# A change to a kernel

A Trainium2 kernel in raw Bass. Each change is traced through the code before it is run; then its result is given, and at the end why.

## The inputs

From the reference program:

~~~python
D_MODEL = 1024
BATCH = 1
SEQ = 256
DEPTH = 2
HEAD_DIM = 64
ROPE_DIM = HEAD_DIM // 4
ROPE_THETA = 500000.0
NORM_EPS = 1e-6
Q_BLOCK = 128
D_FF = 4 * D_MODEL
A_HEADS = 8
A_NOPE = HEAD_DIM - ROPE_DIM
A_KV_RANK = 256
IDX_HEADS = 8
IDX_DIM = 64
TOPK_MAX = 256
B_HEADS = 8
C_HEADS = 16
C_KV_GROUPS = 2
C_HPG = C_HEADS // C_KV_GROUPS
CMP_LEN = 32
CMP_STRIDE = 16
CMP_HIDDEN = 2 * HEAD_DIM
SEL_LEN = 64
SEL_N_MAX = 16
WINDOW = 512
N_BRANCH = 3
FORCE_SCORE = 1e4
AB_WIDTHS = (A_HEADS * HEAD_DIM, A_KV_RANK, ROPE_DIM, IDX_HEADS * IDX_DIM, IDX_DIM, IDX_HEADS,
             B_HEADS * HEAD_DIM, B_HEADS * HEAD_DIM, B_HEADS * HEAD_DIM, B_HEADS)
AB_IN = sum(AB_WIDTHS)
C_WIDTHS = (C_HEADS * HEAD_DIM,) + (C_KV_GROUPS * HEAD_DIM,) * 6 + (C_HEADS * N_BRANCH,)
C_IN = sum(C_WIDTHS)
MIX_WIDTH_AB = (A_HEADS + B_HEADS) * HEAD_DIM
MIX_WIDTH_C = C_HEADS * HEAD_DIM
N_EVEN = (DEPTH + 1) // 2
N_ODD = DEPTH // 2
DEPTH_2 = 1
N_MIXERS = 2
EXPAND = 2
EPS = 1e-6
def setup_inputs(seed=0):
    out = dict(first_inputs(seed))
    for name, value in second_inputs(seed + 1).items():
        if name != "x":
            out[name + "_2"] = value
    return out
def setup_inputs(seed=0):
    import zlib
    import numpy as np
    out = dict(_drawn_inputs(seed))
    spreads = {}
    factors = {'a_kv_norm': 8.0,
     'a_kidx_norm': 3.246,
     'c_b_gate': 4.165,
     'c_pe_k': 21.963,
     'c_pe_v': 8.0,
     'l0_norm_g_2': 3.899,
     'l0_q_norm_g_2': 8.0,
     'l0_k_norm_g_2': 8.0,
     'l0_lam_q1_2': 8.0,
     'l0_lam_k1_2': 8.0,
     'l0_lam_q2_2': 32.544,
     'l0_lam_k2_2': 26.04,
     'l0_head_norm_g_2': 23.799}
    for name, (base, spread) in spreads.items():
        noise = np.random.default_rng([zlib.crc32(name.encode()), seed]).standard_normal(out[name].shape)
        drawn = base * np.exp(spread * noise) if base else spread * noise
        out[name] = __import__('jax').numpy.asarray(drawn.astype(out[name].dtype))
    for name, factor in factors.items():
        out[name] = (out[name] * factor).astype(out[name].dtype)
    return out
~~~

## The kernel

This version passes the check below. Parts that the changes do not touch are left out, as marked.

~~~python
from contextlib import ExitStack
import numpy as np
import concourse.bass as bass
from concourse import mybir
F32 = mybir.dt.float32
F32R = mybir.dt.float32r
ALU = mybir.AluOpType
ACT = mybir.ActivationFunctionType
AX = mybir.AxisListType
P = 128
SEQ = 256
T = SEQ // P
# ... lines 13 to 33 left out
(CKC, CVC, CGL, CQ, CKS, CKW, CVS, CVW, C_IN) = np.cumsum((0,) + C_W).tolist()
# ... lines 35 to 48 left out
LEAD = 3
GW = 512
# ... lines 51 to 58 left out
U_CK = U_CMP + 4
U_CQ2 = U_CK + 4
# ... lines 61 to 68 left out
G_AB, G_KV, G_ABO, G_C, G_CO, G_L = 0, 6, 8, 10, 14, 16
def left(g):
    return g - min(max(g - G_ABO, 0), 2) - min(max(g - G_CO, 0), 2)
# ... lines 72 to 109 left out
        seen = ends[None, :] <= tok[:, None]
# ... lines 111 to 119 left out
        self.eng, self.sem, self.n = eng, sem, 0
# ... lines 121 to 125 left out
def at(n, i=None, per=0):
    return n if i is None else i * per + n
def cnt(step, per, n):
    i, before = step
    return at(before * per + n, i, per)
def program(nc, x, stream, consts_d, cols_d, rows_d, out):
    with ExitStack() as ctx:
        def sb(name, shape, dt=F32):
            return ctx.enter_context(nc.sbuf_tensor(name, shape, dt))
        def sem(name):
            return ctx.enter_context(nc.semaphore(name))
# ... lines 137 to 142 left out
        Y = sb("Y", [P, T, AB_IN])
        QK = sb("QK", [P, 21, SEQ])
# ... lines 145 to 158 left out
        idr = sb("idr", [P, P], F32R)
        mskr = sb("mskr", [P, 2, P], F32R)
# ... lines 161 to 164 left out
        st = sb("st", [P, 160])
        mx = sb("mx", [P, 64, T])
        nb = sb("nb", [P, 64, T])
# ... lines 168 to 177 left out
        pair = [ctx.enter_context(nc.psum_tensor(f"pair{i}", [P, 512], F32)) for i in range(2)]
# ... lines 179 to 187 left out
        sq_done, rstd_done = sem("sq_done"), sem("rstd_done")
        ev_act, ev_dve = sem("ev_act"), sem("ev_dve")
        half_summed = sem("half_summed")
        z_turned, z_act, z_dve = sem("z_turned"), sem("z_act"), sem("z_dve")
        relu_done, sqr_done = sem("relu_done"), sem("sqr_done")
        hid_hi, hid_lo = sem("hid_hi"), sem("hid_lo")
        act_c, dve_c, pool_c = sem("act_c"), sem("dve_c"), sem("pool_c")
        roped = sem("roped")
        a_stat, a_rstd = sem("a_stat"), sem("a_rstd")
# ... lines 197 to 202 stand in the diff
        c_cf, c_scaled, c_added = sem("c_cf"), sem("c_scaled"), sem("c_added")
        q_roped, dve_mid = sem("q_roped"), sem("dve_mid")
        idx_scored, idx_relu, idx_sum = sem("idx_scored"), sem("idx_relu"), sem("idx_sum")
        scored, masked, negated, exped = sem("scored"), sem("masked"), sem("negated"), sem("exped")
# ... lines 207 to 227 left out
        def heads_of(ap, n):
            return ap.rearrange("p t (h d) -> p t h d", h=n)
# ... lines 230 to 236 left out
        def mm3(out_, ah, al, bh, bl, start, stop_):
            nc.tensor.matmul(out_, ah, bh, start=start, stop=False, skip_group_check=True)
            nc.tensor.matmul(out_, ah, bl, start=False, stop=False, skip_group_check=True)
            return nc.tensor.matmul(out_, al, bh, start=False, stop=stop_, skip_group_check=True)
        def pe_group(pe, g, u0, n, w, k0=0, block_b=None, i=None, free=None, after=None):
            for uu in range(n):
# ... lines 243 to 246 left out
                elif uu == 0 and g >= 2:
                    pe.wait_ge(ev_act, left(g - 1))
                    pe.wait_ge(ev_dve, left(g - 1))
                if block_b is not None:
                    pe.wait_ge(lo_out, 4 * block_b + uu + 1)
                for kk in range(2):
                    k = k0 + 2 * uu + kk
                    for t in range(T):
                        ts = slice(t * P, (t + 1) * P)
                        ws = slice(kk * GW, kk * GW + w)
# ... lines 257 to 262 left out
        def pe_turn_block(pe, b, src, ccs=range(4)):
            for cc in ccs:
# ... lines 265 to 267 left out
                for c in range(2):
                    for t in range(T):
                        f = (2 * cc + c) * P
                        last = nc.tensor.transpose(pair[q % 2][:, c * SEQ + t * P:c * SEQ + (t + 1) * P],
                                                   src[:, t, f:f + P], ident)
                last.then_inc(turned, 1)
        def pe_turn_z(pe, z, blocks, bank=None):
# ... lines 275 to 279 left out
            last.then_inc(z_turned, 1)
        def pe_scores(m, qi, ki, half, keys=None, moff=0):
            b = slice(64 * half, 64 * half + 64)
            for t, k0, nk in TK:
                last = nc.tensor.matmul(pair[m % 2][:, k0:k0 + nk], QK[b, qi, t * P:(t + 1) * P],
                                        QK[b, ki, 0:nk], start=True, stop=keys is None,
                                        skip_group_check=True)
# ... lines 287 to 303 left out
        def act_split(act, u, i=None):
# ... lines 305 to 307 left out
            nc.scalar.activation(wh[:, u % SPLIT, :], raw[:, u % RAW, :], ACT.Copy).then_inc(w_hi, 1)
# ... lines 309 to 312 left out
        def act_turn_block(act, b, gain=None, ccs=range(4), k0=0):
            for cc in ccs:
# ... lines 315 to 317 left out
                src = pair[q % 2][:, :].rearrange("p (c s) -> p c s", c=2)
                if gain is None:
                    last = nc.scalar.activation(dst, src, ACT.Copy)
                else:
                    for c in range(2):
                        last = nc.scalar.activation(dst[:, c, :], src[:, c, :], ACT.Copy,
                                                    scale=col[:, gain + 2 * cc + c:gain + 2 * cc + c + 1])
                last.then_inc(hi_out, 1)
        def dve_turn_block(dve, b, gain=None, ccs=range(4), k0=0):
            for cc in ccs:
# ... lines 328 to 331 left out
                src = pair[q % 2][:, :].rearrange("p (c s) -> p c s", c=2)
# ... lines 333 to 349 left out
        def evac(eng, g, u_end, t, dst, scale, w, i=None, view=None):
# ... lines 351 to 354 left out
            if t == 0:
                nc.scalar.activation(dst, src, ACT.Copy, scale=scale[:, 0:1]).then_inc(ev_act, 1)
            else:
                nc.vector.tensor_scalar(dst, src, scale[:, 1:2], None, ALU.mult).then_inc(ev_dve, 1)
        def rope(eng, chain, ap, heads, tmp, done=None):
            x1, x2 = ap[:, :, :, 0:HALF], ap[:, :, :, HALF:ROPE]
            c, s = rope_tab(C_COS, heads), rope_tab(C_SIN, heads)
            n = T * heads * HALF
            tv = [tmp[:, k * n:(k + 1) * n].rearrange("p (t h d) -> p t h d", t=T, h=heads)
                  for k in range(4)]
            chain.link(*[eng.tensor_tensor(tv[k], a, b, ALU.mult)
                         for k, (a, b) in enumerate(((x1, c), (x2, s), (x2, c), (x1, s)))])
            both = [eng.tensor_tensor(x1, tv[0], tv[1], ALU.subtract),
                    eng.tensor_tensor(x2, tv[2], tv[3], ALU.add)]
            if done is None:
                chain.link(*both)
            else:
                for ins in both:
                    ins.then_inc(done, 1)
# ... lines 374 to 381 left out
                     + [[ka[:, t, 2 * i:2 * i + 2, :].rearrange("p h d -> p (h d)") for t in range(T)]
                        for i in range(4)])
        Z_AB = 0
        EARLY = {(1, 1): 0, (1, 3): 1, (2, 1): 2, (2, 3): 3, (4, 2): 4, (4, 3): 5, (5, 2): 6, (5, 3): 7}
# ... lines 386 to 392 stand in the diff
        NZ_C = (len(c_blocks) + 1) // 2
        Z_L = Z_C + NZ_C
        def z_out(z, n, dst, scale=None, bank=None):
            bank = pair[z % 2] if bank is None else bank
            d, s = dst.rearrange("p c s -> p (c s)"), bank[:, 0:n * SEQ]
            if z % 2 == 0:
                ins = nc.scalar.activation(d, s, ACT.Copy, scale=1.0 if scale is None else scale)
            elif scale is None:
                ins = nc.vector.tensor_copy(d, s)
            else:
                ins = nc.vector.tensor_scalar(d, s, scale, None, ALU.mult)
            ins.then_inc((z_act, z_dve)[z % 2], 1)
        def z_free(eng, z):
            if z >= 2:
                eng.wait_ge((z_act, z_dve)[z % 2], z // 2)
# ... lines 408 to 416 left out
        vaf = va[:, :, :].rearrange("p t d -> p (t d)")
        xw = vaf[:, 0:2 * NJ * CG * N_CMP]
        xw_h = xh[:, KD:KD + 4, :].rearrange("p c s -> p (c s)")[:, 0:2 * NJ * CG * N_CMP]
        xw_l = xl[:, KD:KD + 4, :].rearrange("p c s -> p (c s)")[:, 0:2 * NJ * CG * N_CMP]
        pc = vaf[:, 0:T * C_HEADS * N_CMP]
        pct = vaf[0:HPG * N_CMP, 512:1024]
# ... lines 423 to 430 left out
        def spare(j):
            return (QK[:, 8 + 4 * j:12 + 4 * j, :].rearrange("p c s -> p (c s)")
# ... lines 433 to 445 left out
        def map_of(m):
            if m < 8:
                return (B_QB + m // 2, B_KB + m // 2, m % 2,
                        lambda s: Y[:, s, BV + HD * m:BV + HD * (m + 1)])
            if m < 16:
                i = m - 8
                return B_QA + i // 2, B_KA + i // 2, i % 2, lambda s: va[:, s, HD * i:HD * (i + 1)]
# ... lines 453 to 458 stand in the diff
        def c_pt(st, a):
            return pt[:, a, :] if st % 2 == 0 else (abias, work)[a][:, :]
        def c_mix(st):
            return hr[:, st % 2, :].rearrange("p (a t d) -> p a t d", a=2, t=T)
        def c_stat(tile, st):
            return tile[:, 16 + 2 * st:18 + 2 * st, :]
# ... lines 465 to 491 left out
        def _(pe):
            mm = nc.tensor.matmul
# ... lines 494 to 498 left out
            def keep_clock(bank, n):
                for _ in range(n):
                    mm(bank[:, :], zero[:, 0:P], zero[:, :], start=True, stop=True, skip_group_check=True)
            def maps(ms, fill, extra=None, between=None):
                n0, n1 = ms[0], ms[-1] + 1
                keep_clock(pair[0], BURST)
                for m in range(n0, n1 + 3):
                    if m < n1:
# ... lines 507 to 509 left out
                        keep_clock(pair[m % 2], fill.get(m, 4))
# ... lines 511 to 526 left out
            def output_and_turn(g, u0, b, h0):
                pe_group(pe, g, u0, 4, GW, block_b=b)
# ... lines 529 to 535 left out
            def mlp(f0, u0, b):
                for k in range(4):
                    mm(acc[k][:, :], zero[0:1, 0:P], zero[0:1, :], start=True, stop=False,
                       skip_group_check=True)
# ... lines 540 to 573 left out
            def turn_latent():
                pe.wait_ge(ev_act, 3)
                pe.wait_ge(ev_dve, 3)
# ... lines 577 to 582 left out
            def forget_sums():
# ... lines 584 to 591 left out
                mm(misc[0:8, 384:512], lsg[:, 1, :], tri, start=False, stop=True,
                   skip_group_check=True).then_inc(pe_prep, 1)
            for g in range(6):
                def turn_early(uu, g=g):
# ... lines 596 to 602 left out
                    if j < 4:
                        pe.wait_ge(ev_act, j // 2 + 1)
                        pe.wait_ge(ev_dve, j // 2 + 1)
                    if j == 4:
                        pe.wait_ge(roped, 4)
                    if j == 6:
                        pe.wait_ge(q_roped, 2)
# ... lines 610 to 615 left out
            def ab_ready(j):
                if j == 8:
                    pe.wait_ge(dve_prep, 3)
                    pe.wait_ge(ev_act, left(G_KV + 2))
                    pe.wait_ge(ev_dve, left(G_KV + 2))
                    pe.wait_ge(roped, 4)
            blocks(Z_AB, ab_blocks, range(8, NZ_AB), ab_ready)
            pe.wait_ge(z_act, (Z_C + 1) // 2)
            pe.wait_ge(z_dve, Z_C // 2)
            for y in range(IDX_HEADS):
                if y >= 2:
                    pe.wait_ge(idx_relu, y - 1)
                b = slice(64 * (y % 2), 64 * (y % 2) + 64)
                for t, k0, nk in TK:
                    last = mm(pair[y % 2][:, k0:k0 + nk], QK[b, B_QI + y // 2, t * P:(t + 1) * P],
                              QK[b, B_KI, 0:nk], start=True, stop=True, skip_group_check=True)
# ... lines 632 to 655 left out
            pe_group(pe, G_C, U_C, 4, CQ, block_b=3)
            pe_group(pe, G_C + 1, U_CQ, 4, GW, after=turn_compress)
            def query_blocks(j):
                pe.wait_ge(q_roped, 4)
                blocks(Z_C, c_blocks, (j,), lambda j: None)
            pe.wait_ge(dve_prep, 7)
            for k in range(4):
# ... lines 663 to 665 left out
                for j in range(8):
                    ws = slice(j * P, (j + 1) * P)
                    c0 = (kv * NJ + uu * 8 + j) * CG * N_CMP
                    cs = slice(c0, c0 + CG * N_CMP)
# ... lines 670 to 675 left out
            def compressed(uu):
# ... lines 677 to 683 left out
                if uu == 2:
                    pe.wait_ge(dve_prep, 9)
                    for g in range(CG):
                        gs = slice(g * N_CMP, (g + 1) * N_CMP)
                        mm(misc[64 * g:64 * g + 64, 320:320 + N_CMP], col[:, W2K:W2K + HD], gk[:, gs],
                           start=True, stop=True, skip_group_check=True)
                    mm(misc[0:HPG * N_CMP, 336:336 + HD], gvr, col[:, W2V:W2V + HD],
                       start=True, stop=True, skip_group_check=True).then_inc(pe_prep, 1)
# ... lines 692 to 708 stand in the diff
                pb = probs[:, st % 2, :]
                for k, c0 in enumerate((a * P, 2 * P + a * SEQ, 3 * P + a * SEQ)):
                    last = nc.tensor.transpose(ptp[:, k * P:(k + 1) * P], pb[:, c0:c0 + P], ident)
                last.then_inc(s_turned, 1)
# ... lines 713 to 721 left out
            def c_iter(it):
                if 0 <= it - 2 < STEPS_C:
                    c_turn(it - 2, 0)
                if it < STEPS_C:
                    if it == 8:
                        pe.wait_ge(z_act, 8)
                        pe.wait_ge(z_dve, 8)
                    c_scores(it)
                if 0 <= it - 2 < STEPS_C:
                    c_turn(it - 2, 1)
                if 0 <= it - 3 < STEPS_C:
                    c_pv(it - 3)
                if it == 3:
                    pe.wait_ge(q_roped, 6)
                    for j in (3, 4):
                        pe_turn_z(pe, Z_C + j, c_blocks[2 * j:2 * j + 2], acc[j - 1])
                if it in (4, 5):
                    t = it - 4
                    if t == 0:
                        pe.wait_ge(z_act, 8)
                        pe.wait_ge(z_dve, 8)
                        pe.wait_ge(dve_prep, 10)
                    for i in range(HPG):
                        c0 = (t * HPG + i) * CG * N_CMP
                        last = mm(acc[2][:, c0:c0 + CG * N_CMP], QK[:, B_Q + i, t * P:(t + 1) * P],
                                  kct[:, :], start=True, stop=True, skip_group_check=True)
# ... lines 748 to 755 left out
                for at_it, t, half in ((9, 0, 1), (9, 1, 1), (12, 0, 0), (13, 1, 0)):
                    if it == at_it:
# ... lines 758 to 762 left out
                        mm(acc[2 + t][:, :], pct[:, k * P:(k + 1) * P], vcb[:, :],
                           start=True, stop=True, skip_group_check=True).then_inc(pe_prep, 1)
            def first_steps(uu):
                if uu == 0:
                    pe.wait_ge(k_roped, 4)
                    blocks(Z_C, c_blocks, (2,), lambda j: None)
                if uu == 2:
# ... lines 770 to 775 stand in the diff
            pe_group(pe, G_C + 3, U_CQ2, 4, GW, after=first_steps)
            for it in range(2, STEPS_C + 3):
                c_iter(it)
            pe.wait_ge(c_added, STEPS_C)
            pe.wait_ge(dve_prep, 14)
            pe_turn_block(pe, 4, o_tok)
            output_and_turn(G_CO, U_CO, 4, H_M0)
# ... lines 783 to 786 left out
            E0 = left(G_L)
            def attend(u, step):
                for hd in range(HPS):
                    if u == 2 * hd:
                        if hd == 0:
                            pe.wait_ge(z_act, cnt(step, 2, Z_L // 2 + 2))
                            pe.wait_ge(z_dve, cnt(step, 2, Z_L // 2 + 2))
# ... lines 794 to 801 left out
                    if u == 2 * hd + 6:
                        pe.wait_ge(l_w_out, cnt(step, HPS, HPS + hd + 1))
                        pe.wait_ge(l_o_done, cnt(step, HPS, HPS + hd))
                        v0 = 2 * GW + VDIM * hd
                        pe_pv(misc, pt[:, hd % 2, :],
                              lambda c: Y[:, c, v0:v0 + VDIM], VDIM).then_inc(l_pv_done, 1)
                if u == 14:
                    pe.wait_ge(l_o_done, cnt(step, HPS, 2 * HPS))
                    pe.wait_ge(masked, cnt(step, 8, 24))
                    for cc in range(2):
                        for c in range(2):
                            for t in range(T):
                                f = (2 * cc + c) * P
                                last = nc.tensor.transpose(
                                    pair[cc][:, c * SEQ + t * P:c * SEQ + (t + 1) * P],
                                    o_tok[:, t, f:f + P], ident)
                        last.then_inc(l_o_turned, 1)
            def project(step, base, behind=None):
                for j in range(4):
                    def free(j=j):
                        if step[0] is not None or j > 1:
                            pe.wait_ge(ev_act, cnt(step, 4, E0 + j - 1))
                            pe.wait_ge(ev_dve, cnt(step, 4, E0 + j - 1))
                        if step[0] is not None and j < 2:
                            pe.wait_ge(h_done, cnt(step, 4, H_F - 6 + 2 * j))
                    pe_group(pe, j, base + 4 * j, 4, GW, i=step[0], free=free,
                             block_b=6 if step[0] is None and j == 0 else None,
                             after=None if behind is None else lambda uu, j=j: attend(4 * j + uu, behind))
            def head_blocks(step, js):
                pe.wait_ge(l_normed, cnt(step, 1, 1))
                for j in js:
                    if j < 2:
                        pe.wait_ge(l_o_lo, cnt(step, 2, 2))
                    else:
                        pe.wait_ge((z_act, z_dve)[j % 2], cnt(step, 2, (Z_L + j) // 2))
                    src = (j // 2) * GW + (j % 2) * 2 * P
                    pe_turn_z(pe, Z_L + j, [tiles_of(Y, src), tiles_of(Y, src + P)])
            def output(step, base, groups, after=None):
                for half in range(2):
                    def free(half=half):
                        if half == 0:
                            pe.wait_ge(l_o_lo, cnt(step, 2, 4))
                        pe.wait_ge(ev_act, cnt(step, 4, E0 + groups - 1 + half))
                        pe.wait_ge(ev_dve, cnt(step, 4, E0 + groups - 1 + half))
                    pe_group(pe, half, base + 16 + 2 * half, 2, GW, k0=KD, i=step[0], free=free,
# ... lines 847 to 858 left out
        def _(act):
            s_ = nc.scalar
            s_.dma_start(ident, consts_d[:, 0:P]).then_inc(id_in, 16)
            s_.dma_start(col[:, :], cols_d).then_inc(id_in, 16)
            def split(u, i=None):
                act_split(act, u, i)
# ... lines 865 to 868 left out
            def maps(ms, between=None):
                n0, n1 = ms[0], ms[-1] + 1
                for m in range(n0, n1 + 2):
# ... lines 872 to 881 left out
                    if j >= n0 and j % 2 == 1:
# ... lines 883 to 885 left out
                        s_.activation(pt[:, 1, :], ptp[:, 0:KEYS], ACT.Copy).then_inc(p_out[1], 1)
# ... lines 887 to 894 left out
            def mlp(f0, u0):
                def relu(f, u_end, i=None):
# ... lines 897 to 899 left out
                    s_.activation(hr[:, f % 2, :], (ptp, misc)[f % 2][:, 0:SEQ], ACT.Relu).then_inc(relu_done, 1)
                def high(f, u_free, i=None):
                    act.wait_ge(sqr_done, at(f0 + f + 1, i, TPP))
                    act.wait_ge(w_used, at(u_free, i, UPS))
                    s_.activation(hh[:, f % 2, :], hq[:, f % 2, :], ACT.Copy).then_inc(hid_hi, 1)
# ... lines 905 to 926 left out
            for g in range(6):
# ... lines 928 to 933 left out
                else:
                    for uu in range(4):
                        split(4 * g + uu + LEAD)
                        if g == 3 and uu == 0:
                            act.wait_ge(ev_act, 3)
                            act.wait_ge(ev_dve, 3)
                            for t in range(T):
                                s_.activation(hr[:, t, 0:KV_RANK], Y[:, t, ACKV:ACKV + KV_RANK], ACT.Square,
                                              accum_out=ss(S_CKV)[:, t:t + 1])
                            for t in range(T):
                                last = s_.activation(sm[:, t, 0:HD], Y[:, t, AKI:AKI + HD], ACT.Square,
                                                     accum_out=ss(S_KI)[:, t:t + 1])
                            last.then_inc(a_stat, 1)
                        if g == 3 and uu == 2:
                            act.wait_ge(c_turned, 1)
                            for c in range(2):
                                last = s_.activation(xh[:, KD + c, :], ptp[:, c * SEQ:(c + 1) * SEQ], ACT.Copy,
# ... lines 951 to 953 left out
                            s_.activation(fe, fe, ACT.Exp, scale=-1.0).then_inc(act_c, 1)
                            act.wait_ge(act_c, 1)
                            s_.activation(fe, fe, ACT.Ln, bias=1.0).then_inc(act_prep, 1)
                        z = {(1, 2): 0, (2, 2): 2, (4, 3): 4, (5, 3): 6}.get((g, uu))
                        if z is not None:
                            act.wait_ge(z_turned, z + 1)
                            z_out(z, 2, QK[:, 2 * z:2 * z + 2, :])
                    evac(act, g, 4 * g + 4, 0, Y[:, 0, g * GW:g * GW + w], rr(N_A0), w)
# ... lines 962 to 965 left out
            for z in range(8, NZ_AB, 2):
                n = min(2, len(ab_blocks) - 2 * z)
                act.wait_ge(z_turned, z + 1)
                z_out(z, n, QK[:, 2 * z:2 * z + n, :])
            for y in range(IDX_HEADS):
# ... lines 971 to 973 left out
                s_.activation(sm[:, y % 2, :], pair[y % 2][:, 0:KEYS], ACT.Relu).then_inc(idx_relu, 1)
# ... lines 975 to 980 left out
            s_.activation(sml[:, 300:302], sml[:, 300:302], ACT.Exp).then_inc(lam_done, 1)
# ... lines 982 to 986 left out
            evac(act, G_C, U_C + 4, 0, Y[:, 0, 0:CQ], rr(N_A1), CQ)
            split(U_CQ + LEAD)
            act.wait_ge(dve_prep, 5)
            s_.activation(gate, gate, ACT.Tanh, scale=0.5).then_inc(act_prep, 1)
# ... lines 991 to 993 left out
            s_.activation(xw_h[:, :], xw[:, :], ACT.Copy).then_inc(act_prep, 1)
            split(U_CQ + 3 + LEAD)
            evac(act, G_C + 1, U_CQ + 4, 0, Y[:, 0, CQ:CQ + GW], rr(N_A1), GW)
            for uu in range(4):
                split(U_CMP + uu + LEAD)
            act.wait_ge(z_turned, Z_C + 2)
            z_out(Z_C + 1, 2, QK[:, 2:4, :], SCALE)
            split(U_CK + LEAD)
            act.wait_ge(dve_mid, 2)
            s_.activation(gy, gy, ACT.Tanh, scale=0.7978845608028654).then_inc(act_prep, 1)
# ... lines 1004 to 1010 stand in the diff
                if 0 <= st < STEPS_C:
                    act.wait_ge(s_turned, 2 * st + 1)
                    if st >= 2:
                        act.wait_ge(c_mixed, st - 1)
# ... lines 1015 to 1032 stand in the diff
                    act.wait_ge(z_turned, Z_C + 4)
                    z_out(Z_C + 3, 2, QK[:, 4:6, :], SCALE, acc[2])
                if it == 7:
                    act.wait_ge(dve_mid, 3)
                    s_.activation(pc[:, :], pc[:, :], ACT.Exp).then_inc(act_prep, 1)
                if it == 10:
                    for t in range(T):
                        act.wait_ge(pe_prep, 7 + t)
                        s_.activation(o_tok[:, t, 512:1024], acc[2 + t][:, :], ACT.Copy).then_inc(o_seeded, 1)
# ... lines 1042 to 1053 left out
            E0 = left(G_L)
            def attend(u, step):
                for hd in range(HPS):
                    if u == 2 * hd + 2:
                        for a in range(2):
# ... lines 1059 to 1061 left out
                            for t, k0, nk in TK:
                                last = s_.activation(prob(hd, a)[:, k0:k0 + nk], sm[:, a, k0:k0 + nk], ACT.Exp,
                                                     bias=nb[:, m, t:t + 1], scale=L_SCALE,
                                                     accum_out=su[:, m, t:t + 1])
                            last.then_inc(exped, 1)
                    if u == 2 * hd + 7:
                        act.wait_ge(l_pv_done, cnt(step, HPS, hd + 1))
                        for t in range(T):
                            o0 = t * VDIM
                            last = s_.activation(hr[:, hd % 2, o0:o0 + VDIM], misc[:, o0:o0 + VDIM],
                                                 ACT.Square, accum_out=o_ss(hd)[:, t:t + 1])
                        last.then_inc(l_o_squared, 1)
                if u == 15:
                    for cc in range(2):
                        act.wait_ge(l_o_turned, cnt(step, 2, cc + 1))
                        s_.activation(xh[:, KD + 2 * cc:KD + 2 * cc + 2, :].rearrange("p c s -> p (c s)"),
                                      pair[cc][:, :], ACT.Copy).then_inc(l_o_hi, 1)
            def project(u, step, base):
                if u in (3, 7, 13, 15):
# ... lines 1081 to 1085 left out
                    evac(act, j, base + 4 * j + 4, 0, Y[:, 0, j * GW:(j + 1) * GW], rr(N_L), GW, step[0])
                slots = (4, 8) if step[0] is None else (5, 10)
                if u in slots:
                    j = slots.index(u)
                    act.wait_ge(ev_act, cnt(step, 4, E0 + j + 1))
                    act.wait_ge(ev_dve, cnt(step, 4, E0 + j + 1))
                    s_.activation(spare(j), Y[:, :, j * GW:(j + 1) * GW], ACT.Square).then_inc(l_squared, 1)
                if u == 16:
                    act.wait_ge(ev_act, cnt(step, 4, E0 + 4))
                    act.wait_ge(ev_dve, cnt(step, 4, E0 + 4))
                    s_.activation(spare(2), Y[:, :, 3 * GW:4 * GW], ACT.Tanh, scale=0.5).then_inc(l_z_tanh, 1)
                if u in (17, 19):
                    j = u - 17
                    act.wait_ge(z_turned, cnt(step, 4, Z_L + j + 1))
                    z_out(j, 2, QK[:, 2 * j:2 * j + 2, :], col[:, (GQ, GK)[j // 2]:(GQ, GK)[j // 2] + 1])
# ... lines 1101 to 1116 left out
        def _(pool):
            g = nc.gpsimd
            pc_ = Chain(pool, pool_c)
# ... lines 1120 to 1126 left out
            def residual_rstd(n, count):
                pool.wait_ge(sq_done, count)
                pool_rsqrt(rr(n), ss(n), D, pc_.link).then_inc(rstd_done, 1)
            def mlp_rstd(n, count):
                pool.wait_ge(sq_done, count)
                pc_.link(pool_rsqrt(rr(n), ss(n), D, pc_.link))
# ... lines 1133 to 1147 left out
            pool.wait_ge(ev_act, 3)
            pool.wait_ge(ev_dve, 3)
            tmp = hq[:, :, :].rearrange("p a s -> p (a s)")
            rope(g, pc_, Y[:, :, AKR:AKR + HD].unsqueeze(2), 1, tmp)
# ... lines 1152 to 1155 left out
            pc_.link(pool_rsqrt(rr(S_CKV), ss(S_CKV), KV_RANK, pc_.link))
            pool_rsqrt(rr(S_KI), ss(S_KI), HD, pc_.link).then_inc(a_rstd, 1)
            pool.wait_ge(ev_act, 4)
            pool.wait_ge(ev_dve, 4)
            rope(g, pc_, heads_of(Y[:, :, AQI:AQI + 512], 8), 8, tmp, roped)
            for m in AB_MAPS:
                pool.wait_ge(exped, m + 1)
                g.tensor_tensor(cf[:, m, :], su[:, m, :], mone[:, :], ALU.pow).then_inc(cf_done, 1)
# ... lines 1164 to 1169 stand in the diff
                if c0 == CVC:
                    pool.wait_ge(ev_act, left(G_C + 1))
                    pool.wait_ge(ev_dve, left(G_C + 1))
                else:
                    pool.wait_ge(k_roped, 2)
                for t in range(T):
                    v = Y[:, t, c0:c0 + P].rearrange("p (g d) -> p g d", g=CG)
                    g.tensor_copy(dst[:, t].rearrange("p (g a) d -> p g a d", g=CG),
# ... lines 1178 to 1183 stand in the diff
                                             mone[:, 0:1].unsqueeze(2).broadcast_to([P, 2, T]), ALU.pow))
                    g.tensor_tensor(c_stat(cf, it), c_stat(rs, it),
                                    gate_t[:, :, 1:3, it].rearrange("p t b -> p b t"), ALU.mult).then_inc(c_cf, 1)
                st = it - 3
                if st >= 0:
# ... lines 1189 to 1192 left out
                    pc_.link(g.tensor_tensor(tsum, c_mix(st)[:, 0], c_mix(st)[:, 1], ALU.add))
# ... lines 1194 to 1199 left out
            pc_.link(pool_rsqrt(rr(N_L), ss(N_L), D, pc_.link))
# ... lines 1201 to 1206 left out
            def norm(step):
                pool.wait_ge(l_rsqrt, cnt(step, 2, 2))
                for t in range(T):
                    v = Y[:, t, 0:2 * GW].rearrange("p (h d) -> p h d", d=HD)
# ... lines 1211 to 1257 left out
        def _(dve):
            v_ = nc.vector
            ch = Chain(dve, dve_c)
            def split(u, i=None):
                dve_split(dve, u, i)
# ... lines 1263 to 1274 left out
            def mask_max(m, bias, cq=None, step=(None, 0)):
# ... lines 1276 to 1286 left out
                if cq is None:
                    v_.tensor_scalar(nb[:, m, :], mx[:, m, :], -(SCALE if m < 16 else L_SCALE), None, ALU.mult).then_inc(negated, 1)
                else:
                    ch.link(v_.scalar_tensor_tensor(out=fm[:, m, :], in0=mx[:, m, :], scalar=SCALE, in1=cq,
                                                    op0=ALU.mult, op1=ALU.add))
                    v_.tensor_tensor(nb[:, m, :], cq, fm[:, m, :], ALU.subtract).then_inc(negated, 1)
# ... lines 1293 to 1356 left out
            tmp = pt[:, :, :].rearrange("p a s -> p (a s)")
            for g in range(6):
                w = min(GW, AB_IN - g * GW)
                for uu in range(4):
                    split(4 * g + uu + LEAD)
                    if g == 3 and uu == 0:
                        dve.wait_ge(c_in, 32)
                        dve.wait_ge(ev_act, 3)
                        dve.wait_ge(ev_dve, 3)
# ... lines 1366 to 1388 left out
                    if g == 5 and uu == 0:
                        dve.wait_ge(dve_prep, 3)
                        dve.wait_ge(ev_act, 5)
                        dve.wait_ge(ev_dve, 5)
# ... lines 1393 to 1401 left out
                if z is not None:
                    dve.wait_ge(z_turned, z + 1)
# ... lines 1404 to 1407 left out
            for z in range(9, NZ_AB, 2):
                dve.wait_ge(z_turned, z + 1)
# ... lines 1410 to 1440 left out
            v_.tensor_copy(idr[:, :], ident).then_inc(masks_set, 1)
            v_.tensor_copy(mskr[:, :, :], caus[:, 0:P].unsqueeze(1).broadcast_to([P, 2, P])).then_inc(masks_set, 1)
# ... lines 1443 to 1449 left out
            tmp = vaf[:, 512:1024]
# ... lines 1451 to 1454 left out
            dve.wait_ge(ev_act, left(G_C + 1))
            dve.wait_ge(ev_dve, left(G_C + 1))
            rope(v_, ch, heads_of(Y[:, :, CKC:CKC + P], 2), 2, tmp, k_roped)
# ... lines 1458 to 1466 left out
            for kv, bank in enumerate((ptp, misc)):
                for g in range(CG):
                    for a in range(2):
                        hb = slice(64 * a, 64 * a + 64)
# ... lines 1471 to 1484 left out
            evac(dve, G_C + 1, U_CQ + 4, 1, Y[:, 1, CQ:CQ + GW], rr(N_A1), GW)
            split(U_CMP + LEAD)
            dve.wait_ge(dve_prep, 7)
            dve.wait_ge(ev_act, left(G_C + 2))
            dve.wait_ge(ev_dve, left(G_C + 2))
            rope(v_, ch, heads_of(Y[:, :, CQ:CQ + GW], 8), 8, tmp, q_roped)
            for uu in range(1, 4):
                split(U_CMP + uu + LEAD)
            dve.wait_ge(z_turned, Z_C + 1)
            z_out(Z_C, 2, QK[:, 0:2, :], SCALE)
            dve.wait_ge(w_used, U_CMP + 4)
            ch.link(v_.tensor_copy(gx, misc[0:CG * N_CMP, 0:2 * P]))
            ch.link(v_.tensor_tensor(gy, gx, gx, ALU.mult))
            ch.link(v_.tensor_scalar(gy, gy, 0.044715, 1.0, ALU.mult, ALU.add))
# ... lines 1499 to 1514 left out
            for g in range(CG):
                gb = slice(64 * g, 64 * g + 64)
# ... lines 1517 to 1522 left out
            evac(dve, G_C + 2, U_CK + 4, 1, Y[:, 1, CKS:CKS + GW], rr(N_A1), GW)
            dve.wait_ge(ev_act, left(G_C + 3))
            dve.wait_ge(ev_dve, left(G_C + 3))
# ... lines 1526 to 1532 stand in the diff
            pct_t = [pc[:, t * NH * N_CMP:(t + 1) * NH * N_CMP].rearrange("p (h n) -> p h n", n=N_CMP)
                     for t in range(T)]
            pcall = pc[:, :].rearrange("p (h n) -> p h n", n=N_CMP)
# ... lines 1536 to 1552 stand in the diff
                    dve.wait_ge(c_cf, st + 1)
                    if st >= 2:
                        dve.wait_ge(c_added, st - 1)
                    v_.tensor_tensor(c_mix(st), misc[:, 0:2 * P].rearrange("p (a t d) -> p a t d", a=2, t=T),
                                     c_stat(cf, st).unsqueeze(3).broadcast_to([P, 2, T, HD]),
# ... lines 1558 to 1567 stand in the diff
                if it == 6:
                    dve.wait_ge(pe_prep, 5)
                    ch.link(*[v_.tensor_tensor(pct_t[t], acc[2][:, t * NH * N_CMP:(t + 1) * NH * N_CMP]
                                               .rearrange("p (h n) -> p h n", n=N_CMP),
# ... lines 1572 to 1574 left out
                    ch.link(v_.tensor_reduce(cmx, pcall, AX.X, ALU.max))
                    ch.link(v_.tensor_scalar(cmx, cmx, FLOOR, None, ALU.max))
                    v_.tensor_tensor(pcall, pcall, over_keys, ALU.subtract).then_inc(dve_mid, 1)
                if it == 7:
                    dve.wait_ge(act_prep, 5)
                    ch.link(v_.tensor_reduce(cmx, pcall, AX.X, ALU.add))
                    ch.link(v_.tensor_scalar(cmx, cmx, 1e-30, None, ALU.max))
                    ch.link(v_.reciprocal(cmx, cmx))
                    ch.link(v_.tensor_tensor(cm3, cm3, gate_t[:, :, 0, :], ALU.mult))
# ... lines 1584 to 1595 left out
            output_and_turn(G_CO, U_CO, 5, G_MLP1)
# ... lines 1597 to 1606 left out
            E0 = left(G_L)
            zs = Y[:, :, 3 * GW:4 * GW]
            def attend(u, step):
# ... lines 1610 to 1620 left out
                for hd in range(HPS):
                    if u == 2 * hd + 3:
                        dve.wait_ge(exped, cnt(step, 8, 16 + 2 * hd + 2))
                        both = slice(16 + 2 * hd, 18 + 2 * hd)
# ... lines 1625 to 1628 left out
                    if u == 2 * hd + 4:
                        dve.wait_ge(l_first, cnt(step, HPS, hd + 1))
                        dve.wait_ge(l_coef, cnt(step, HPS, hd + 1))
                        for t, k0, nk in TK:
                            ks = slice(k0, k0 + nk)
# ... lines 1634 to 1648 left out
                if u == 15:
                    for cc in range(2):
# ... lines 1651 to 1653 left out
                        v_.tensor_tensor(dst, pair[cc][:, :], hi, ALU.subtract).then_inc(l_o_lo, 1)
            def project(u, step, base):
# ... lines 1656 to 1663 left out
                if u in slots:
                    j = slots.index(u)
                    dve.wait_ge(l_squared, cnt(step, 2, j + 1))
                    v_.tensor_reduce(qss3[:, :, 8 * j:8 * j + 8], spare(j).rearrange("p t (h d) -> p t h d", d=HD),
                                     AX.X, ALU.add).then_inc(l_sums, 1)
                if u in (17, 19):
                    j = u - 16
                    dve.wait_ge(z_turned, cnt(step, 4, Z_L + j + 1))
# ... lines 1672 to 1767 left out
~~~

## The check

Each version is built for the chip and then run in the instruction-level simulator with its race detector on. The run must end, and the outputs must be finite and agree with the reference within bounds. A version can fail by a data race, a semaphore race, a deadlock, NaN or inf, wrong values, a read of memory that it has not written, or a refusal by the build. The simulator fills memory that was never written with NaN and refuses most reads of bytes that still belong to an earlier tile.

## Change 1, to the kernel above

~~~diff
--- before.py
+++ after.py
@@ -197,6 +197,7 @@
         c_turned, c_hi, c_lo = sem("c_turned"), sem("c_hi"), sem("c_lo")
         dve_prep, act_prep, pe_prep = sem("dve_prep"), sem("act_prep"), sem("pe_prep")
         kv_doubled = sem("kv_doubled")
+        pad_zeroed, k_padded = sem("pad_zeroed"), sem("k_padded")
         masks_set, k_roped, o_seeded = sem("masks_set"), sem("k_roped"), sem("o_seeded")
         c_scored, c_peaked, c_exped = sem("c_scored"), sem("c_peaked"), sem("c_exped")
         s_turned, c_copied, c_mixed = sem("s_turned"), sem("c_copied"), sem("c_mixed")
@@ -386,7 +387,7 @@
         NZ_AB = (len(ab_blocks) + 1) // 2
         kcd = ka[:, :, 0:4, :]
         vcd = ka[:, :, 4:8, :]
-        B_Q, B_KS, B_KW = 0, 8, 9
+        B_Q, B_PAD = 0, 8
         c_blocks = ([tiles_of(Y, CQ + P * i) for i in range(4)] + [tiles_of(Y, CKS), tiles_of(Y, CKW)]
                     + [tiles_of(Y, CQ + P * i) for i in range(4, HPG)])
         Z_C = NZ_AB
@@ -453,6 +454,8 @@
             raise ValueError(m)
         AB_MAPS = range(0, 16)
         STEPS_C = C_HEADS
+        def c_keys(g):
+            return QK[:, B_PAD + 2 * g:B_PAD + 2 * g + 2, :]
         FLOOR = -1e20
         def c_bank(st, t):
             return (pair, acc)[t][st % 2][:, 0:2 * (t + 1) * P]
@@ -692,17 +695,15 @@
             pe_group(pe, G_C + 2, U_CK, 4, GW, after=compressed)
             def c_scores(st):
                 i, g = divmod(st, CG)
-                b = slice(64 * g, 64 * g + 64)
                 if st >= 2:
                     pe.wait_ge(c_exped, 2 * (st - 1))
+                banks = [c_bank(st, t).rearrange("p (a k) -> p a k", a=2) for t in range(T)]
                 for t in range(T):
-                    n = (t + 1) * P
-                    s2 = c_bank(st, t).rearrange("p (a k) -> p a k", a=2)
-                    mm(s2, QK[b, B_Q + i, t * P:(t + 1) * P], QK[b, B_KS:B_KS + 2, 0:n],
+                    mm(banks[t], QK[:, B_Q + i, t * P:(t + 1) * P], c_keys(g)[:, :, 0:(t + 1) * P],
                        start=True, stop=False, skip_group_check=True)
-                    last = mm(s2[:, :, t * P:n], idr[:, :], mskr[:, :, :], start=False, stop=True,
-                              skip_group_check=True)
-                last.then_inc(c_scored, 1)
+                for t in range(T):
+                    mm(banks[t][:, :, t * P:(t + 1) * P], idr[:, :], mskr[:, :, :], start=False, stop=True,
+                       skip_group_check=True).then_inc(c_scored, 1)
             def c_turn(st, a):
                 pe.wait_ge(c_exped, 2 * st + a + 1)
                 pe.wait_ge(c_copied, 2 * st + a)
@@ -770,6 +771,7 @@
                     pe.wait_ge(masks_set, 2)
                     pe.wait_ge(z_act, 7)
                     pe.wait_ge(z_dve, 7)
+                    pe.wait_ge(k_padded, 1)
                     c_iter(0)
                 if uu == 3:
                     c_iter(1)
@@ -1004,7 +1006,12 @@
             for uu in range(1, 4):
                 split(U_CK + uu + LEAD)
             evac(act, G_C + 2, U_CK + 4, 0, Y[:, 0, CKS:CKS + GW], rr(N_A1), GW)
-            for uu in range(4):
+            split(U_CQ2 + LEAD)
+            act.wait_ge(z_turned, Z_C + 3)
+            act.wait_ge(pad_zeroed, 1)
+            s_.activation(c_keys(0)[0:64, :, :].rearrange("p c s -> p (c s)"), pair[Z_C % 2][0:64, :],
+                          ACT.Copy).then_inc(k_padded, 1)
+            for uu in range(1, 4):
                 split(U_CQ2 + uu + LEAD)
             for it in range(1, STEPS_C + 2):
                 st = it - 2
@@ -1015,18 +1022,19 @@
                     s_.activation(c_pt(st, 0), ptp[:, 0:KEYS], ACT.Copy).then_inc(c_copied, 1)
                 st = it - 1
                 if st < STEPS_C:
-                    act.wait_ge(c_peaked, 2 * (st + 1))
                     if st >= 2:
                         act.wait_ge(s_turned, 2 * (st - 1))
                     nbs, sus = c_stat(nb, st), c_stat(su, st)
                     pb = probs[:, st % 2, :]
-                    for a in range(2):
-                        for t in range(T):
+                    for t in range(T):
+                        act.wait_ge(c_peaked, 2 * st + t + 1)
+                        for a in range(2):
                             n = (t + 1) * P
                             c0 = t * 2 * P + a * n
                             last = s_.activation(pb[:, c0:c0 + n], c_bank(st, t)[:, a * n:(a + 1) * n], ACT.Exp,
                                                  bias=nbs[:, a, t:t + 1], accum_out=sus[:, a, t:t + 1])
-                        last.then_inc(c_exped, 1)
+                            if t == 1:
+                                last.then_inc(c_exped, 1)
                 if it == 1:
                     evac(act, G_C + 3, U_CQ2 + 4, 0, Y[:, 0, CQ + GW:CQ + 2 * GW], rr(N_A1), GW)
                 if it == 4:
@@ -1164,6 +1172,7 @@
             mlp_rstd(N_M0, 2)
             mlp(0)
             residual_rstd(N_A1, 3)
+            g.memset(QK[:, B_PAD:B_PAD + 4, :], 0.0).then_inc(pad_zeroed, 1)
             g.memset(kct, 0.0)
             g.memset(o_tok[:, :, 0:512], 0.0).then_inc(pool_const, 1)
             for c0, dst in ((CVC, vcd), (CKC, kcd)):
@@ -1178,6 +1187,10 @@
                                   v.unsqueeze(2).broadcast_to([P, CG, 2, HD])).then_inc(kv_doubled, 1)
             pool.wait_ge(dve_prep, 6)
             for it in range(STEPS_C + 3):
+                if it == 1:
+                    pool.wait_ge(ev_act, left(G_CO))
+                    pool.wait_ge(ev_dve, left(G_CO))
+                    rope(g, pc_, heads_of(Y[:, :, CQ + GW:CQ + 2 * GW], 8), 8, vaf[:, 512:1024], q_roped)
                 if it < STEPS_C:
                     pool.wait_ge(c_exped, 2 * it + 2)
                     pc_.link(g.tensor_tensor(c_stat(rs, it), c_stat(su, it),
@@ -1526,7 +1539,9 @@
             rope(v_, ch, heads_of(Y[:, :, CKS:CKS + 2 * P], 4), 4, tmp, k_roped)
             split(U_CQ2 + LEAD)
             dve.wait_ge(z_turned, Z_C + 3)
-            z_out(Z_C + 2, 2, QK[:, B_KS:B_KS + 2, :])
+            dve.wait_ge(pad_zeroed, 1)
+            v_.tensor_copy(c_keys(1)[64:128, :, :].rearrange("p c s -> p (c s)"),
+                           pair[Z_C % 2][64:128, :]).then_inc(z_dve, 1)
             for uu in range(1, 4):
                 split(U_CQ2 + uu + LEAD)
             NH = C_HEADS
@@ -1536,17 +1551,17 @@
             cm3 = cmx.rearrange("p (t h) -> p t h", t=T)
             over_keys = cmx.unsqueeze(2).broadcast_to([P, T * NH, N_CMP])
             for it in range(STEPS_C + 3):
+                if it < STEPS_C:
+                    for t in range(T):
+                        dve.wait_ge(c_scored, 2 * it + t + 1)
+                        v_.tensor_reduce(c_stat(nb, it)[:, :, t], c_bank(it, t).rearrange("p (a k) -> p a k", a=2),
+                                         AX.X, ALU.max, negate=True).then_inc(c_peaked, 1)
                 st = it - 2
                 if 0 <= st < STEPS_C:
                     dve.wait_ge(s_turned, 2 * st + 2)
                     if st >= 2:
                         dve.wait_ge(c_mixed, st - 1)
                     v_.tensor_copy(c_pt(st, 1), ptp[:, 0:KEYS]).then_inc(c_copied, 1)
-                if it < STEPS_C:
-                    dve.wait_ge(c_scored, it + 1)
-                    for t in range(T):
-                        v_.tensor_reduce(c_stat(nb, it)[:, :, t], c_bank(it, t).rearrange("p (a k) -> p a k", a=2),
-                                         AX.X, ALU.max, negate=True).then_inc(c_peaked, 1)
                 st = it - 3
                 if st >= 0:
                     dve.wait_ge(c_mixed, st + 1)
@@ -1558,10 +1573,6 @@
                                      ALU.mult).then_inc(c_scaled, 1)
                 if it == 1:
                     evac(dve, G_C + 3, U_CQ2 + 4, 1, Y[:, 1, CQ + GW:CQ + 2 * GW], rr(N_A1), GW)
-                if it == 2:
-                    dve.wait_ge(ev_act, left(G_CO))
-                    dve.wait_ge(ev_dve, left(G_CO))
-                    rope(v_, ch, heads_of(Y[:, :, CQ + GW:CQ + 2 * GW], 8), 8, tmp, q_roped)
                 if it == 4:
                     dve.wait_ge(z_turned, Z_C + 5)
                     z_out(Z_C + 4, 2, QK[:, 6:8, :], SCALE, acc[3])
~~~

### Trace

1. The diff, hunk by hunk.
 - New semaphores `pad_zeroed`, `k_padded`.
 - `B_KS, B_KW = 8, 9` become `B_PAD = 8`; `c_keys(g)` is QK rows 8+2g..9+2g, so rows 8..11 in all.
 - PE `c_scores`: K=128 contraction against padded keys; both score matmuls first, then two mask matmuls; `c_scored` rises 2 per step.
 - PE `first_steps`, uu==2: adds a wait on `k_padded`.
 - ACT: copies partitions 0..63 of `pair[Z_C % 2]` into `c_keys(0)`, after `pad_zeroed`.
 - ACT exp loop: t outer, a inner; `c_peaked` wait per t; `c_exped` raised at t==1 only.
 - Pool: memset of QK rows 8..11; rope of the second query half moved in at it==1, scratch `vaf[:, 512:1024]`.
 - DVE: copies partitions 64..127 into `c_keys(1)`, raises `z_dve`; peaks moved ahead of the pt copy; rope removed.

2. Padding shape. `QK = sb("QK", [P, 21, SEQ])` is F32. `c_keys(0)[0:64]` takes partitions 0..63 of both blocks (CKS, CKW), and `c_keys(1)[64:128]` the upper ones. `c_blocks` puts head group g at partitions 64g, as the old slice `b = slice(64*g, 64*g+64)` did. Pool's zero fill covers the other halves, so a K=128 product over a query block adds the other head times zero. The query must be finite: rows 0..7 hold turned, scaled queries. Does anything else use rows 8..11 in this phase? `QK[:, B_Q + i]` reaches 0..7, and the C outputs printed go to 0:2, 2:4, 4:6, 6:8. `spare(j)` uses 8.. only in the later L phase. Values are right.

3. Memset timing. It follows `residual_rstd(N_A1, 3)`, which begins `pool.wait_ge(sq_done, count)`. Could it overwrite AB queries still being read? AB rows 8..11 are read by PE's indexer score matmuls, ahead of the AB maps, and the third residual norm follows the AB output and the MLP, whose inputs depend on those maps. The sq_done increment therefore comes after them by data dependency. The old z_out into rows 8,9 came still later. Closed through `sq_done`.

4. Source bank. Old `z_out(Z_C + 2, ...)` read `pair[z % 2]`, with z=Z_C+2, hence `pair[Z_C % 2]`: the same bank. Parity of z was DVE (`scale is None`, `tensor_copy`, z_dve), and the code has `dve.wait_ge(z_turned, Z_C + 1); z_out(Z_C,...)`, so Z_C is odd. `z_dve` still receives one increment, so its count holds. Two readers of one bank now: ACT on partitions 0..63, DVE on 64..127. Those are quadrants 0,1 against 2,3; the PSUM page says different quadrants of one bank may be accessed together. No collision there.

5. Who rewrites that bank? `pair[Z_C%2]`=pair[1]. PE's `c_iter(0)` writes `c_bank(0,0)`=pair[0], and `c_iter(1)` writes pair[1]; both sit after `pe.wait_ge(z_dve, 7)` and `pe.wait_ge(k_padded, 1)`. Both readers are awaited. Does `pe_group`, uu 0..3 of G_C+3, write the pairs? Its output banks are on unprinted lines; before the change the same wait at uu==2 covered this bank's only reader, and at uu==0,1 the bank is not used by a z turn after Z_C+2. Fine.

6. Deadlock question around the new waits. ACT reaches `z_turned >= Z_C+3` after `split(U_CQ2 + LEAD)`; PE turns it in `first_steps(0)`, called around unit U_CQ2. PE needs weights for U_CQ2 and perhaps U_CQ2+1..3, supplied by splits up to U_CQ2+LEAD. DVE already did the very same split-then-wait, so PE progress up to that turn needs nothing ACT has not issued. `pad_zeroed` is early on Pool, before `kv_doubled`. No cycle.

7. `c_scored` counting. Step 0: t=0 gives 1, t=1 gives 2; DVE waits `2*it + t + 1` = 1, 2. Step 15: 31, 32. `c_peaked` per step 2: ACT waits `2*st+t+1` = 1,2 .. 31,32. All consistent, and the semaphores are raised on in-order matmuls and on one DVE queue. The L phase uses other names (`masked`, `l_*`).

8. PE bank conflict question: t=0 score and mask in `pair[st%2]`, t=1 in `acc[st%2]`. DVE starts on pair when c_scored=2st+1, after the t=0 mask matmul; the t=1 mask then writes acc. Different banks. ACT exp of t=0 waits c_peaked 2st+1 and reads pair, while DVE reduces acc; distinct banks again. Accumulation: score start=True clears its own bank, and the other bank's start does not clear it. Mask columns: pair t=0 [:, :, 0:128] with n=128, acc [128:256] of 256; moving free size 2*128=256. Fine. N for t=1 is 512, at the bank limit.

9. `c_exped`. For t==1 a=0 then a=1 each raise 1: 2 per step. `c_turn(st,0)` waits 2st+1: this arrives on the a=0,t=1 activation, and t=0 for both a earlier on ACT's in-order FIFO. The transposes for a read columns a*128, 256+a*256, 384+a*256, matching c0 = a*128 and 256+a*256. `c_scores(st)` waits `2*(st-1)`, i.e. all exps of st-2. Its pair bank was read earlier on ACT. Fine. ACT overwriting probs of st-2 waits `s_turned >= 2*(st-1)`. Unchanged.

10. DVE reorder. At it the peaks wait c_scored(it) before copying pt(it-2). PE `c_iter(it)`: c_turn(it-2,0), c_scores(it), c_turn(it-2,1). c_turn(it-2,0) waits `c_copied >= 2(it-2)`, i.e. the copy of step it-3, a=1, issued by DVE in iteration it-1. c_scores(it) waits c_exped 2(it-1), step it-2, whose exps need peaks of it-2. So DVE peaks(it) need only things from earlier DVE iterations. c_turn(it-2,1) waits c_copied 2(it-2)+1, by ACT. In ACT iteration it' the copy of st=it'-2 precedes exps of it'-1. No cycle. `nb` stat slot is per step, so no reuse hazard.

11. The rope on Pool. It runs at it==1, before Pool's `c_exped >= 4`. It waits `ev_act, ev_dve >= left(G_CO)` = 16-... : left(14)=14-2-0=12, i.e. G_C+3 evacuated. ACT and DVE evacuate at their it==1, after exps of step 0 (ACT) and peaks(1) (DVE). DVE at it=1 needs c_scored 4, PE c_iter(1), nothing from Pool past it==0. ACT's dependence on Pool's loop up to there: none. PE waits `q_roped >= 6` at it==3 in c_iter; before it c_pv(0) raises mixing for DVE at its it=3, which waits `c_cf`. No cycle: Pool's rope needs no later PE step. `rope` with done increments 2: q_roped 4 to 6. The sources Y and sincos tables are SBUF, legal on Pool.

12. Scratch of that rope. `vaf[:, 512:1024]` is the DVE `tmp`; n = 2*8*8 = 128 words, 4n = 512, so it fits exactly. What else lives there? `pc = vaf[:, 0:T*C_HEADS*N_CMP]` with N_CMP about 15 or 16: 2*16*16=512 at most, ending at 512. `pct = vaf[0:HPG*N_CMP, 512:1024]` overlaps the scratch. Writers of pct come after DVE it==7 normalisation, which needs PE's it==4 products. Those wait on the q blocks turned after `q_roped >= 6`, which is the rope's end. Ordered transitively: Pool rope done, PE turn, ACT/DVE z_out, PE scores, DVE. Earlier DVE use: rope of CKS with `tmp` raised `k_roped`; its scratch reads are ordered before the final adds' `k_roped` increments. Do those reach Pool? PE waits `k_roped >= 4` in first_steps(0), then c_scored, then exps, then Pool's `c_exped >= 2`. Yes. `xw` occupies vaf from 0 up to 2*NJ*CG*N_CMP, read much earlier by DVE and ACT, also before.

13. Pool's internal ordering. The rope goes through `pc_.link`, with both adds covered by q_roped; the next `c_stat` operations touch other bytes. Pool rope then in-place Y x1, x2: the products read x1,x2, linked before writes. Next link counting: `Chain` waits its own count. DVE's later use of that part of vaf is on unprinted lines only.

14. Weighing. No fault follows from the printed lines. The riskiest new access is the two-engine read of `pair[Z_C % 2]`, closed by disjoint quadrants and by PE's waits on `k_padded` and `z_dve`; next is the Pool scratch, closed by `c_exped` and `q_roped`. The forecast is a pass.

Verdict before the run: it passes the check (chance of passing: 77 in 100).

### Result

The version passed the check. It also gave the right result on a Trainium2 chip.

## Why change 1 passed

A near version failed with a data race:

~~~text
RaceCondition: Serialization hazard (Pool instruction with Q7 core 4 writing SBUF partitions 64-79 then Pool instruction with Q7 core 0 writing SBUF partitions 64-79): the earlier instruction is Pool instruction #84 and engine Pool is only synchronized with Pool instructions through #83 when the current instruction issues; two Q7 cores both reading, or both writing, the same 16 SBUF partitions at the same time can corrupt data and hang the Pool engine (seen on trn2 hardware). Make the Pool engine wait for the earlier instruction's completion before it issues the current one.
Earlier instruction:
[cut]
~~~

From that version to this one:

~~~diff
--- before.py
+++ after.py
@@ -1173,6 +1173,5 @@
             mlp(0)
             residual_rstd(N_A1, 3)
-            g.memset(c_keys(0)[64:128, :, :], 0.0)
-            g.memset(c_keys(1)[0:64, :, :], 0.0).then_inc(pad_zeroed, 1)
+            g.memset(QK[:, B_PAD:B_PAD + 4, :], 0.0).then_inc(pad_zeroed, 1)
             g.memset(kct, 0.0)
             g.memset(o_tok[:, :, 0:512], 0.0).then_inc(pool_const, 1)
~~~

The easiest place to break was the Pool zero fill of the padded keys. The version writes `g.memset(QK[:, B_PAD:B_PAD + 4, :], 0.0)` from partition 0 across all 128, so Q7 core k writes partitions 16k to 16k+15. An earlier full-width Pool instruction divides the partitions the same way, and no two cores meet.

The near version wrote `g.memset(c_keys(0)[64:128, :, :], 0.0)`. Cores count from the operand's start partition, so core 0 takes 64-79. The message names exactly that: core 4 writing 64-79 in Pool instruction #84, then core 0 writing 64-79, with Pool synchronized only through #83. The earlier instruction is likely the last one of `residual_rstd(N_A1, 3)`, which raises `rstd_done` without a link; its name is cut off. The rule comes from the message; the GPSIMD page agrees that consecutive Pool instructions are no barrier between cores.

The wider fill also covers the halves that ACT and DVE fill, and both wait on `pad_zeroed` before copying. Elsewhere, the two engines read `pair[Z_C % 2]` in different quadrants, and PE waits on `k_padded` and `z_dve` before reusing it.

The trace in hindsight. The forecast was right. Steps 4 and 5 closed the shared bank soundly, and step 12 the Pool scratch; the checks of steps 7 to 10 recount correctly, as do `left(G_CO)` = 12 in step 11 and 4 × 128 = 512 words in step 12. The gap is that no step asked which Q7 core writes which partitions in the new memset; steps 3 and 13 took up only its timing and Pool's links. Steps 3, 5, 6 and 12 rested partly on left-out lines: the AB readers, the banks and weight waits of `pe_group`, and the code around `pct`. The simulator pass settles those doubts for the checker; the chip run gave a right result.

To carry over. When a change adds a Pool instruction, count its Q7 cores from the operand's start partition and compare with Pool instructions not yet awaited; a 64-start slice behind an unawaited full-width write puts two cores on the same 16 partitions.
